# A change to a kernel

A Trainium2 kernel in raw Bass. Each change is traced through the code before it is run; then its result is given, and at the end why.

## The inputs

From the reference program:

~~~python
D_MODEL = 1024
BATCH = 1
SEQ = 256
DEPTH = 2
DEC_BATCH = 8
DEC_SEQ = 4
PAST_LEN = 2048
PAGE_SIZE = 128
N_MIXERS = 4
GROUP_W = D_MODEL // N_MIXERS
MIX_W = N_MIXERS * GROUP_W
HEAD_DIM = 64
N_HEADS = GROUP_W // HEAD_DIM
SSM_STATE = 64
SSM_GROUPS = 2
CONV_W = 4
D_FF = ((8 * D_MODEL // 3 + 127) // 128) * 128
CHUNK = 64
EPS = 1e-6
ROPE_BASE = 10000.0
RET_IN = 4 * GROUP_W
SSM_CONV_CH = GROUP_W + 2 * SSM_GROUPS * SSM_STATE
SSM_IN = GROUP_W + SSM_CONV_CH + N_HEADS
GDN_CONV_CH = 3 * GROUP_W
GDN_IN = GDN_CONV_CH + GROUP_W + 2 * N_HEADS
MLSTM_IN = 4 * GROUP_W + 2 * N_HEADS
IN_DIM = RET_IN + SSM_IN + GDN_IN + MLSTM_IN
kernel_name = "hymba_four_recurrent_group_decoder_step"
~~~

The reference program's inputs, by name, type and shape:

~~~text
x_prompt: float32 [1, 256, 1024]
x_sample: float32 [8, 4, 1024]
state_ret: float32 [2, 8, 4, 64, 64]
state_ssm: float32 [2, 8, 4, 64, 64]
state_ssm_conv: float32 [2, 8, 3, 512]
state_gdn: float32 [2, 8, 4, 64, 64]
state_gdn_conv: float32 [2, 8, 3, 768]
state_mlstm_C: float32 [2, 8, 4, 64, 64]
state_mlstm_n: float32 [2, 8, 4, 64]
state_mlstm_m: float32 [2, 8, 4]
w_in: float32 [2, 1024, 3860]
w_out: float32 [2, 1024, 1024]
norm_sandwich: float32 [2, 6, 1024]
ffn_w_gate: float32 [2, 2, 1024, 2816]
ffn_w_up: float32 [2, 2, 1024, 2816]
ffn_w_down: float32 [2, 2, 2816, 1024]
ret_norm: float32 [2, 256]
ssm_conv_w: float32 [2, 4, 512]
ssm_conv_b: float32 [2, 512]
ssm_dt_bias: float32 [2, 4]
ssm_A_log: float32 [2, 4]
ssm_D: float32 [2, 4]
ssm_norm: float32 [2, 256]
gdn_conv_w: float32 [2, 4, 768]
gdn_dt_bias: float32 [2, 4]
gdn_A_log: float32 [2, 4]
gdn_norm: float32 [2, 256]
mlstm_i_bias: float32 [2, 4]
mlstm_f_bias: float32 [2, 4]
mlstm_norm: float32 [2, 256]
~~~

## The kernel

This version passes the check below. Parts that the changes do not touch are left out, as marked.

~~~python
from contextlib import ExitStack
import numpy as np
import concourse.bass as bass
from concourse import mybir
F32 = mybir.dt.float32
F32R = mybir.dt.float32r
ALU = mybir.AluOpType
ACT = mybir.ActivationFunctionType
AX = mybir.AxisListType.X
P = 128
D = 1024
KT = D // P
SEQ = 256
DEPTH = 2
# ... lines 15 to 17 left out
T = SEQ + NS
H, HD = 4, 64
GW = 256
FF = 2816
FT = FF // P
# ... lines 23 to 39 left out
NPT = 30
# ... lines 41 to 47 left out
RING = 4
SLOT = KT * 256
DOWN = (8, 8, 6)
PAIRS = FT // 2
FFN_SLOTS = 2 * PAIRS + 4 * len(DOWN)
N_IN = len(BLOCKS)
POS_FFN = (0, FFN_SLOTS + N_IN + 4)
POS_IN = FFN_SLOTS
POS_OUT = POS_IN + N_IN
N_POS = 2 * FFN_SLOTS + N_IN + 4
POSITIONS = N_POS + 1
assert POSITIONS % RING == 0
PER_SLOT = POSITIONS // RING
H_CREDIT = 2
Y_CREDIT = 4
# ... lines 63 to 107 left out
    pos = np.concatenate([np.arange(SEQ), PAST + np.arange(NS) % LS]).astype(np.float32)
# ... lines 109 to 194 left out
def trunk_kernel(nc, I, O):
    ctx = ExitStack()
    with ctx:
# ... lines 198 to 203 left out
        def sem(name):
            if name not in named:
                named[name] = ctx.enter_context(nc.semaphore(name))
            return named[name]
# ... lines 208 to 211 left out
        big, bigR = sb2("big", [P, NPT, T])
        y, yR = sb2("y", [P, KT, T])
        ring, ringR = sb2("ring", [P, RING, SLOT])
        rrow = sb("rrow", [P, T])
        lnr = sb("lnr", [P, T])
        ssum = sb("ssum", [P, T])
        sq = sb("sq", [P, 2, T])
        sg = sb("sg", [P, 2, T])
# ... lines 220 to 241 left out
        low, lowR = (v[:, 0:FT * T].rearrange("p (k t) -> p k t", k=FT) for v in (arena, arenaR))
# ... lines 243 to 252 left out
        def part(flat, at, *shape):
# ... lines 254 to 275 left out
        sine3 = part(onfin, 0, 3, T)
        er = sb("er", [P, 6, P + NS])
        accB, accC, prodB = (er[:, :, :].rearrange("p a n -> p (a n)")[:, n * T:(n + 1) * T] for n in range(3))
# ... lines 279 to 284 left out
        urow = sb("urow", [P, T])
        r2row = sb("r2row", [P, T])
        mL, mPv = urow[0:H, :], r2row[0:H, :]
        mR = rrow[0:H, :]
        eI = aH
        eD = mPv
        mm = sb("mm", [H, DEPTH, NB])
# ... lines 292 to 296 left out
        kb = sq
        ctmp = part(arena, NC * (3 + SEQ) + NC * NB * (3 + LS), NC, NB, LS)
        C4 = sg[:, :, :].rearrange("p a t -> p (a t)")[:, 0:NC * NS].rearrange("p (c b t) -> p c b t", c=NC, b=NB)
# ... lines 300 to 303 left out
        whigh, whighR = sb2("whigh", [P, 2, SLOT])
        Snat = part(whigh[:, 1, :], 0, 2, NB, HD)
        KX = part(whigh[:, 0, :], 0, 2, NB * HD)
        XX = sb("XX", [P, 2, 8, HD])
        tmask = part(lastTf, 0, 2, 4, HD)
        at_full = part(xPf, 0, 2, 2, 2, P)
# ... lines 310 to 316 left out
        KW = {"gdn": KWg, "ssd": part(xPf, 1808, 3, H, HD), "ret": part(lastTf, 512, 3, H, HD)}
        KW["ml"] = KW["ret"]
        V = {"gdn": Vg, "ssd": part(xPf, 1040, 3, H, HD), "ret": part(onfin, 0, 3, H, HD), "ml": Vm}
        DT = {"gdn": DTg, "ssd": part(yflat, 0, 2, 2, 2, P), "ret": part(yflat, 1024, 2, 2, 2, P),
              "ml": part(whigh[:, 0, :], 1024, 2, 2, 2, P)}
        DT2 = {"gdn": DT2g, "ssd": yflat[:, 2048:2048 + NS], "ret": yflat[:, 2048 + P:2048 + P + NS], "ml": DT2m}
        QX = {"gdn": part(xSf, 0, H, 4, NS), "ret": part(hdnf, 0, H, 4, NS), "ssd": part(hdnf, 2 * T, H, 4, NS),
              "ml": part(hdnf, 6 * T, H, 4, NS)}
        SX = {"gdn": Sx0, "ret": part(xPf, 0, 4, H, HD), "ssd": part(hdnf, 4 * T, 4, H, HD), "ml": Sx1}
        VW2 = ssum[:, 0:HD]
# ... lines 327 to 331 left out
        ps = ctx.enter_context(nc.psum_tensor("ps", [P, 8, 512], F32))
# ... lines 333 to 335 left out
        ident, ones, bdones = C("ident"), C("ones"), C("bdones")
# ... lines 337 to 369 left out
        QT = {"gdn": 0, "ssd": 11, "ret": 14, "ml": 22}
# ... lines 371 to 376 left out
        LOW = [VTL["ret"], VTL["ret"] + 1, VTL["ssd"], VTL["ssd"] + 1, VTL["gdn"], VTL["gdn"] + 1, QT["gdn"], QT["gdn"] + 1]
        def pair(ap, n0, n1):
            return ap[:, n0:n1, :].rearrange("p k t -> p (k t)")
# ... lines 380 to 402 stand in the diff
                if 0 <= n < 2 * PAIRS:
                    return (up_used if n % 2 else gate_used)(l, f, n // 2)
                if 2 * PAIRS <= n < FFN_SLOTS:
                    mp, part = divmod(n - 2 * PAIRS, 3)
                    if part < 2:
                        return sem("down_part_done"), l * 16 + f * 8 + 2 * mp + part + 1
                    return sem("post_product_done"), l * 24 + 16 * f + 2 * mp + 2
            if pos < POS_OUT:
                return sem("proj_done"), l * NPT + 2 * (pos - POS_IN) + 2
            return sem("post_product_done"), l * 24 + 8 + 2 * (pos - POS_OUT) + 2
# ... lines 413 to 419 left out
        def _(sp):
            def hold(s, v):
                sp.wait_ge(s, v)
                sp.sem_inc(sem("sp_held"), 1)
            def load(l, pos, rows, src, free=None):
                if free is None:
                    if pos >= RING:
                        free = used(l, pos - RING)
                    elif l:
                        free = used(l - 1, POSITIONS - RING + pos if pos < RING - 1 else POSITIONS - RING - 1)
                    else:
                        free = sem("y_done"), Y_CREDIT
                hold(*free)
                s = pos % RING
                sp.dma_start(ring[:, s, 0:rows * 256].rearrange("p (k n) -> p k n", k=rows),
                             src).then_inc(w_in_s[s], 16)
            def ffn(l, f):
# ... lines 437 to 439 left out
                pos = POS_FFN[f]
# ... lines 441 to 452 left out
                for mp in range(4):
                    for part, n in enumerate(DOWN):
                        load(l, pos + 3 * mp + part, n, wdd[:, 8 * part:8 * part + n, 256 * mp:256 * mp + 256])
            def mixer_states(l):
# ... lines 457 to 469 left out
                hold(sem("state_last"), when("state_last", l, "ret"))
                store_last("p_ret", S1["ret"])
                hold(sem("sadd_read"), when("sadd_read", l, "ret"))
                store_samples("s_ret", SX["ret"], sem("stored_ret"))
                hold(sem("state_last"), when("state_last", l, "gdn"))
                store_last("p_gdn", S1["gdn"])
                hold(sem("sadd_read"), when("sadd_read", l, "gdn"))
                store_samples("s_gdn", SX["gdn"], sem("mixers_stored"))
                hold(sem("sadd_read"), when("sadd_read", l, "ssd"))
                for h in range(H):
                    sp.dma_start(O["s_ssm"][bass.ds(l, 1), :, h].rearrange("o b d e -> d (o b) e"), Snat[rows(h % 2), h // 2])\
                        .then_inc(sem("stored_ssd"), 16)
# ... lines 482 to 485 left out
            for l in range(DEPTH):
# ... lines 487 to 491 left out
                for i in range(4):
                    load(l, POS_OUT + i, KT, wo[:, :, 256 * i:256 * i + 256])
# ... lines 494 to 505 left out
        def _(pe):
            def mm(out, lhsT, rhs, start=True, stop=True, **k):
                return pe.matmul(out, lhsT, rhs, start=start, stop=stop, **k)
            def tr(out, in_):
                return pe.transpose(out, in_, ident[0:in_.shape[0], 0:in_.shape[0]])
            def hold(s, v):
                pe.wait_ge(s, v)
                pe.sem_inc(sem("pe_held"), 1)
            def slot_ready(l, pos, j=0):
                hold(sem("weights_split"), l * N_POS + pos + 1 + j * 4)
            hdnR = hdn[:, :, :].bitcast(F32R)
            def first(l, tr, base, outs, dones):
                def cols(k, t):
                    return slice(k * 256 + t * P, k * 256 + t * P + P)
                def part(k):
# ... lines 521 to 526 left out
                slot_ready(l, base)
                for k in range(KT):
                    hold(sem("hdn_high"), tr * 8 + k + 1)
                    part(k)
# ... lines 531 to 546 left out
                slot_ready(l, base + 1)
# ... lines 548 to 551 left out
            def product(out, pos, t, rows, xh, xl, start=True, stop=True, order=range(KT)):
                wl, wh = ringR[:, pos % RING], high(pos)
                cols = [slice(k * 256 + t * P, k * 256 + t * P + P) for k in range(rows)]
                for k in range(rows):
                    mm(out, wh[:, cols[k]], xh[:, k, :], start and k == 0, False)
                for k in range(rows):
                    mm(out, wl[:, cols[k]], xh[:, k, :], False, False)
                for k in range(rows):
                    g = mm(out, wh[:, cols[k]], xl[:, order[k], :], False, stop and k == rows - 1)
                return g
# ... lines 562 to 573 left out
            def ffn(l, f):
                post = 2 * f
                tile = l * 44 + f * 22
                def pair(pos, tile0, j):
                    for n, done in enumerate(("gate_done", "up_done")):
                        slot_ready(l, pos + n, j)
                        for t in range(2):
                            hold(sem("h_done" if n else "silu_done"), tile0 + t + 1)
                            product(ps[:, 2 * t + n, 0:T], pos + n, t, KT, hdnR, yR)\
                                .then_inc(sem(done), 1)
                base = POS_FFN[f]
                hold(sem("silu_done"), tile + 2)
                hold(sem("h_done"), tile + 2)
                first(l, 3 * l + 2 * f, base, [[ps[:, 2 * t + n, 0:T] for t in range(2)] for n in range(2)],
                      ("gate_done", "up_done"))
                with pe.Fori(0, PAIRS // 2) as j:
# ... lines 590 to 617 stand in the diff
                    n = mm(ps[:, 4, 0:T], ones, y[:, k, :], k == 0, k == KT - 1)
                n.then_inc(sem("norm_sum"), 1)
            marks = {}
            def mark(ins, kind, l, *key):
# ... lines 622 to 624 left out
            def need(kind, l, *key):
                hold(sem(kind), when(kind, l, *key))
            def out_part(l, m, mixers):
                wl, wh = ringR[:, POS_OUT % RING], high(POS_OUT)
                bank = BANK1[m]
                for x_ in mixers:
                    need("mixed_ready", l, x_)
                    if x_ == "ret":
                        hold(sem("y_done"), l * 24 + 8 + m + 1)
                    for k in (OUT_T[x_], OUT_T[x_] + 1):
                        c = slice(k * 256 + m * P, k * 256 + m * P + P)
                        mm(ps[:, bank, 0:T], wh[:, c], hdnR[:, k, :], x_ == "ret" and k == 0, False)
                        mm(ps[:, bank, 0:T], wl[:, c], hdnR[:, k, :], False, False)
                        g = mm(ps[:, bank, 0:T], wh[:, c], bigR[:, LOW[k], :], False, x_ == "ml" and k == KT - 1)
                return g
            def mixers(l):
                l1 = l + 1
                def tile(i):
                    hold(sem("proj_read"), l * NPT + i - 1)
                    if i % 2 == 0:
                        slot_ready(l, POS_IN + i // 2)
                    product(ps[:, i % 2, 0:T], POS_IN + i // 2, i % 2, KT, hdnR, yR).then_inc(sem("proj_done"), 1)
# ... lines 647 to 663 left out
                def cumulated():
# ... lines 665 to 671 left out
                    mm(tb[:, 0, :], ones, G[:, 0, :])
                    mm(tb[:, 1, :], ones, G[:, 1, :])
# ... lines 674 to 679 left out
                def qk_norms():
# ... lines 681 to 683 left out
                    for n in range(4):
                        g = mm(ps[:, 4 + n, 0:T], bdones, (sg, sq)[n // 2][:, n % 2, :])
# ... lines 686 to 815 left out
                    tiles = (KTL[m],) if m == "ssd" else (KTL[m], KTL[m] + 1)
# ... lines 817 to 869 left out
                def dups(m, bank):
# ... lines 871 to 874 left out
                    for h in range(H):
                        b, a = (h // 2, h % 2) if m == "ssd" else (h % 2, h // 2)
                        src = qi[:, a, P:] if m == "ssd" else big[:, QT[m] + a, SEQ:T]
# ... lines 878 to 955 left out
                def weights_sum(c, bank):
# ... lines 957 to 978 left out
                    g.then_inc(sem("den_done"), 1)
# ... lines 980 to 1017 left out
                def after(kind, *key):
                    need(kind, l, *key)
# ... lines 1020 to 1073 left out
                dups("gdn", 6)
# ... lines 1075 to 1088 left out
                after("qx_ready", "gdn")
# ... lines 1090 to 1108 left out
                dups("ret", 0)
# ... lines 1110 to 1123 left out
                after("qx_ready", "ret")
# ... lines 1125 to 1134 left out
                after("state_last", "ret")
# ... lines 1136 to 1144 left out
                after("sadd_read", "ret")
                sums("ret", (0, 1))
                turn("ml", (0, 1), 4, 5)
                after("raw_made", "ssd", 0)
                out("ssd", 1, 6)
                hold(sem("snat_read"), l * 2 + 2)
                dups("ssd", 7)
                after("out_root", "ret")
                after("state_last", "gdn")
# ... lines 1154 to 1159 left out
                after("raw_made", "ssd", 1)
                out("ssd", 2, 6)
                after("sadd_read", "gdn")
# ... lines 1163 to 1167 left out
                after("raw_made", "ssd", 2)
                after("qx_ready", "ssd")
# ... lines 1170 to 1172 left out
                after("state_last", "ssd")
# ... lines 1174 to 1178 left out
                after("out_root", "gdn")
                sums("ssd", (2,))
                hold(sem("ssd_state_read"), l1)
                dups("ml", 0)
                out("ml", 0, 3)
                after("state_first", "ml")
                after("sadd_read", "ssd")
                weights_sum(0, 7)
                out("ml", 1, 4)
# ... lines 1188 to 1205 stand in the diff
                hold(sem("last_ready"), 2 * l1)
                for t in range(NC):
                    g = tr(ps[0:27, (4, 5, 7)[t // 4], (t % 4) * P:(t % 4 + 1) * P], last[:, t, :])
                g.then_inc(sem("last_turned"), 1)
            for l in range(DEPTH):
# ... lines 1211 to 1215 left out
                for i in range(1, 4):
                    slot_ready(l, POS_OUT + i)
                    for t in range(2):
                        m = 2 * i + t
                        hold(sem("y_done"), l * 24 + 8 + m + 1)
                        product(ps[:, BANK1[m % 4], 0:T], POS_OUT + i, t, KT, hdnR, bigR, order=LOW)\
# ... lines 1222 to 1226 left out
            pe.wait_ge(sem("y_done"), 24 * DEPTH + Y_CREDIT)
            for k in range(KT):
                pe.wait_ge(sem("x_done"), 24 * DEPTH + k + 1)
# ... lines 1230 to 1233 left out
        def _(act):
            A = act.activation
            n_chain = [0]
            def link(l, ins):
                n_chain[0] += 1
                ins.then_inc(sem("act_chain"), 1)
                act.wait_ge(sem("act_chain"), n_chain[0])
            act.sem_inc(sem("y_done"), Y_CREDIT)
            act.sem_inc(sem("silu_done"), H_CREDIT)
# ... lines 1243 to 1250 left out
            def upper(l, pos, rows=KT, free=None, j=0):
                s, v = ring_pos(l, pos)
                act.wait_ge(w_in_s[s], v + j * 16)
                if free:
                    act.wait_ge(*free)
# ... lines 1256 to 1262 stand in the diff
                    A(hdn[:, k, :].bitcast(F32R), y[:, k, :], ACT.Copy).then_inc(sem("hdn_high"), 1)
            def logs():
                act.preload_act_table_set("natural_log_exp_and_others")
            def root(l, src, out, done):
                link(l, A(lnr[:, :], src, ACT.Ln, bias=epsc[:, :], scale=1.0 / D))
                A(out, lnr[:, :], ACT.Exp, scale=-0.5).then_inc(sem(done), 1)
            def norm_first():
# ... lines 1270 to 1274 left out
                act.wait_ge(sem("norm_sum"), 1)
# ... lines 1276 to 1278 left out
            def between(l, post, after):
                tr = 3 * l + post
                act.wait_ge(sem("norm_sum"), tr + 2)
                root(l, ps[:, 4, 0:T], rrow[:, :], "rrow_ready")
                if tr == 3 * DEPTH - 1:
# ... lines 1284 to 1288 left out
            def products(l, post, ms):
                for m in ms:
                    g = gpost[:, l, post, m:m + 1]
# ... lines 1292 to 1299 stand in the diff
            def ffn(l, f):
                base = POS_FFN[f]
                def silus(i0):
                    for t in range(2):
                        act.wait_ge(sem("gate_done"), i0 + t + 1)
                        act.wait_ge(sem("h_done"), i0 + t - 1 + H_CREDIT)
                        A(sg[:, t, :], ps[:, 2 * t, 0:T], ACT.Silu).then_inc(sem("silu_done"), 1)
                act.preload_act_table_set("silu_and_others")
                i0 = l * 2 * FT + f * FT
                upper(l, base + 2)
                silus(i0)
                upper(l, base + 3, free=up_used(l, f, 0))
                with act.Fori(0, PAIRS // 2) as j:
                    for t in range(2):
                        silus(i0 + 2 + j * 4 + 2 * t)
                        upper(l, base + 2 * t + 4, free=gate_used(l, f, j * 2 + t + 1), j=j)
                        upper(l, base + 2 * t + 5, free=up_used(l, f, j * 2 + t + 1), j=j)
                logs()
                pos = base + 2 * PAIRS
                for mp in range(4):
                    for part, rows in enumerate(DOWN):
                        n = 3 * mp + part
                        if n >= 2:
                            upper(l, pos + n, rows, used(l, pos + n - 2))
                    if mp:
                        products(l, 2 * f, (2 * mp - 2, 2 * mp - 1))
                if f == 0:
                    next_upper(l, POS_IN)
                elif l + 1 < DEPTH:
# ... lines 1329 to 1335 left out
            def need(kind, l, *key):
                act.wait_ge(sem(kind), when(kind, l, *key))
            def mixers(l):
                l1 = l + 1
                def evacuate(i):
                    act.wait_ge(sem("proj_done"), l * NPT + i + 1)
                    src = ps[:, i if i < 4 else i % 2, 0:T]
                    if i in CONV_T:
                        ct = CONV_T.index(i)
                        A(big[:, i, 0:SEQ], src[:, 0:SEQ], ACT.Identity, bias=cbias[:, ct:ct + 1], scale=taps[:, ct, 3:4])
                        A(xP[:, ct, 3:], src[:, 0:SEQ], ACT.Copy)
                        g = A(xS[:, ct, :, 3:], src[:, SEQ:].rearrange("p (b t) -> p b t", t=LS), ACT.Copy)
                    elif i in (6, 7, 20, 21):
                        g = A(big[:, i, :], src, ACT.Silu)
                    elif i >= 28:
                        g = A(big[:, i, :], src, ACT.Tanh, scale=0.5)
                    elif i in (16, 17, 24, 25):
                        g = A(big[:, i, :], src, ACT.Copy, scale=HD ** -0.5)
                    else:
                        g = A(big[:, i, :], src, ACT.Copy)
# ... lines 1356 to 1368 left out
                def qk_squares():
                    act.wait_ge(sem("conv_silu"), l * NC + 6)
                    act.wait_ge(sem("conv_s_silu"), l * 2 + 1)
                    A(sg[:, :, :], big[:, 0:2, :], ACT.Square)
                    A(sq[:, :, :], big[:, 2:4, :], ACT.Square).then_inc(sem("qk_squared"), 1)
# ... lines 1374 to 1380 left out
                def qk_roots():
                    act.wait_ge(sem("qk_norms_done"), l1)
                    for n in range(4):
                        g = A((sg, sq)[n // 2][:, n % 2, :], ps[:, 4 + n, 0:T], ACT.Ln, bias=epsc[:, :])
                    link(l, g)
                    A(sg[:, :, :], sg[:, :, :], ACT.Exp, scale=-0.5)
                    A(sq[:, :, :], sq[:, :, :], ACT.Exp, scale=-0.5).then_inc(sem("qk_norms_read"), 1)
# ... lines 1388 to 1459 left out
                def square(m):
                    if m in ("ret", "gdn"):
                        need("raw_copied", l, m, 2)
                    elif m == "ssd":
                        act.wait_ge(sem("ssd_gated"), l1)
                    else:
                        need("raw_made", l, m, 2)
                    mark(A(SQ[m], RAW[m], ACT.Square), "out_squared", l, m)
                def roots(m, banks):
# ... lines 1469 to 1477 left out
                    mark(g, "out_root", l, m)
                def mixed_high(m):
                    need("mixed", l, m)
                    if m == "gdn":
                        need("out_done", l, "ssd", 2)
                    ot = OUT_T[m]
                    g = A(hdn[:, ot:ot + 2, :].bitcast(F32R), RAW[m], ACT.Copy)
                    mark(g, "mixed_high", l, m)
# ... lines 1486 to 1489 left out
                def floors(c, bank):
                    act.wait_ge(sem("den_done"), l * 3 + c + 1)
                    o, L = CH[c]
                    A(SQ["ml"][:, :, o:o + L], B(bank, 2, L), ACT.Abs)
                    A(RN["ml"][:, :, o:o + L], ps[:, bank, 256:256 + 2 * L].rearrange("p (t n) -> p t n", t=2), ACT.Exp, scale=-1.0)\
                        .then_inc(sem("floor_ready"), 1)
# ... lines 1496 to 1513 left out
                decay_exps("gdn", 0, 4)
                decay_exps("gdn", 1, 5)
                evacuate(16)
                decay_exps("gdn", 2, 6)
# ... lines 1518 to 1545 left out
                decay_exps("ssd", 0, 6)
                decay_exps("ssd", 1, 7)
# ... lines 1548 to 1550 left out
                decay_exps("ssd", 2, 1)
# ... lines 1552 to 1566 left out
                decay_exps("ml", 0, 4)
                decay_exps("ml", 1, 5)
                mixed_high("ret")
                decay_exps("ml", 2, 1)
                roots("gdn", (2, 3))
                first_state("ml", 4)
# ... lines 1573 to 1589 stand in the diff
                ffn(l, 0)
                between(l, 0, POS_IN + 1)
                mixers(l)
                for i in (2, 3):
                    next_upper(l, POS_OUT + i)
                    products(l, 1, (2 * i - 4, 2 * i - 3))
                next_upper(l, POS_FFN[1])
                products(l, 1, (4, 5, 6, 7))
                between(l, 1, POS_FFN[1] + 1)
# ... lines 1599 to 1609 left out
        def _(dve):
            TT, TS, STT, CP = dve.tensor_tensor, dve.tensor_scalar, dve.scalar_tensor_tensor, dve.tensor_copy
            n_chain = [0]
            def link(l, ins):
                n_chain[0] += 1
                ins.then_inc(sem("dve_chain"), 1)
                dve.wait_ge(sem("dve_chain"), n_chain[0])
            dve.sem_inc(sem("h_done"), H_CREDIT)
            dve.memset(epsc[:, :], EPS)
            dve.memset(gb2[:, :, 12:16], 0.0)
            link(0, dve.memset(ssum[:, :], 0.0))
            for tile in (wghf[:, KT * 20:].bitcast(F32R), wgfR[:, KT * 20:]):
                CP(tile, ssum[:, 0:P - 20])
# ... lines 1623 to 1635 left out
            def upper(out, in_):
                return CP(out, in_)
            def lower(out, in_, high):
                return TT(out, in_, high, ALU.subtract)
            def lower_weights(l, pos, rows=KT, j=0):
                dve.wait_ge(sem("weights_high"), l * N_POS + pos + 1 + j * 4)
                n = rows * 256
                lower(ringR[:, pos % RING, 0:n], ring[:, pos % RING, 0:n], high(pos)[:, 0:n].bitcast(F32)).then_inc(sem("weights_split"), 1)
# ... lines 1644 to 1646 left out
            def low_halves(tr):
                for n in range(2):
                    ks = slice(4 * n, 4 * n + 4)
                    dve.wait_ge(sem("hdn_high"), tr * 8 + 4 * n + 4)
                    lower(yR[:, ks, :], y[:, ks, :], hdn[:, ks, :]).then_inc(sem("hdn_low"), 1)
            def norm_first():
                lower_weights(0, 0)
                dve.wait_ge(sem("norm_sum"), 1)
                dve.wait_ge(sem("r2_ready"), 1)
                CP(s0[:, :], ps[:, 4, 0:T])
                for k in range(KT):
                    normed(0, 0, k)
# ... lines 1659 to 1682 stand in the diff
            def between(l, p, after):
                tr = 3 * l + p
                last = tr == 3 * DEPTH - 1
                dve.wait_ge(sem("rrow_ready"), tr + 1)
                if not last:
                    dve.wait_ge(sem("cross_sum"), tr + 1)
                    link(l, TT(urow[:, :], ps[:, 6, 0:T], rrow[:, :], ALU.mult))
                    link(l, STT(urow[:, :], ps[:, 5, 0:T], 2.0, urow[:, :], ALU.mult, ALU.add))
                    link(l, TT(urow[:, :], urow[:, :], rrow[:, :], ALU.mult))
                    TT(s0[:, :], s0[:, :], urow[:, :], ALU.add).then_inc(sem("sum_ready"), 1)
                for ks in ((k,) for k in range(KT)) if last else ((0,), (1,), (2, 3), (4, 5), (6, 7)):
                    n = len(ks)
                    ys, xs = (v[:, ks[0]:ks[0] + n, :] for v in (y, x))
                    link(l, TT(ys, ys, bc(rrow[:, :], 1, n), ALU.mult))
                    TT(xs, xs, ys, ALU.add).then_inc(sem("x_done"), n)
                    if not last:
                        if ks[0] == 0:
                            dve.wait_ge(sem("r2_ready"), tr + 2)
                        dve.wait_ge(sem("x_done"), KT * (tr + 1) + ks[-1] + 1)
                        for k in ks:
                            normed(tr + 1, 6 * l + 2 * p + 2, k)
                if not last:
                    low_halves(tr + 1)
                    lower_weights((tr + 1) // 3, after)
            def layer_parameters(l):
# ... lines 1708 to 1719 left out
                link(l, upper(wgh[:, :, :].bitcast(F32R), wg[:, :, :]))
                lower(wgR[:, :, :], wg[:, :, :], wgh[:, :, :]).then_inc(sem("layer_params"), 1)
                dve.wait_ge(sem("layer_params"), l1)
            def ffn(l, f):
                base = POS_FFN[f]
                def hidden(i, tile, t):
                    dve.wait_ge(sem("silu_done"), i + 1 + H_CREDIT)
                    dve.wait_ge(sem("up_done"), i + 1)
                    h, hR, highR = (v[:, bass.ds(tile, 1), :].rearrange("p o t -> p (o t)")
                                    for v in (low, lowR, bigR))
                    TT(h, sg[:, t, :], ps[:, 2 * t + 1, 0:T], ALU.mult).then_inc(sem("h_product"), 1)
                    dve.wait_ge(sem("h_product"), i + 1)
                    upper(highR, h).then_inc(sem("h_high"), 1)
                    dve.wait_ge(sem("h_high"), i + 1)
                    lower(hR, h, highR.bitcast(F32)).then_inc(sem("h_done"), 1)
                i = l * 2 * FT + f * FT
                lower_weights(l, base + 2)
# ... lines 1737 to 1740 left out
                lower_weights(l, base + 3)
                with dve.Fori(0, PAIRS // 2) as j:
                    for t in range(2):
                        i = l * 2 * FT + f * FT + j * 4 + 2 * t + 2
                        lower_weights(l, base + 2 * t + 4, j=j)
                        hidden(i, j * 4 + 2 * t + 2, 0)
                        hidden(i + 1, j * 4 + 2 * t + 3, 1)
                        lower_weights(l, base + 2 * t + 5, j=j)
# ... lines 1749 to 1751 left out
                for mp in range(4):
                    for part, rows in enumerate(DOWN):
                        n = 3 * mp + part
                        if n >= 2:
                            lower_weights(l, pos + n, rows)
                    if mp:
                        add_squares(l, 2 * f, 2 * mp - 2)
                        add_squares(l, 2 * f, 2 * mp - 1)
                if f == 0:
                    lower_weights(l, POS_IN)
                elif l + 1 < DEPTH:
                    lower_weights(l + 1, 0)
# ... lines 1764 to 1771 left out
            def need(kind, l, *key):
                dve.wait_ge(sem(kind), when(kind, l, *key))
            def mixers(l):
# ... lines 1775 to 1777 left out
                def weights(n):
                    lower_weights(l, POS_IN + n)
                def conv(ct):
# ... lines 1781 to 1783 left out
                    for j in (0, 1, 2):
                        g = STT(out, xP[:, ct, j:j + SEQ], taps[:, ct, j:j + 1], out, ALU.mult, ALU.add)
# ... lines 1786 to 1789 left out
                def sample_conv(n):
# ... lines 1791 to 1798 left out
                    for j in (1, 2, 3):
                        link(l, TT(cs, xS[:, c0:c1, :, j:j + LS], bcw(j), ALU.mult))
                        link(l, TT(ct, ct, cs, ALU.add))
                    TT(ct, ct, cbias[:, c0:c1].unsqueeze(2).unsqueeze(3).broadcast_to([P, c1 - c0, NB, LS]), ALU.add)\
# ... lines 1803 to 1806 left out
                def gate_logits():
                    dve.wait_ge(sem("gates_turned"), l1)
                    TT(U[:, 0:2, :], B(4, 2, 20), bc(gbias[:, :], 1, 2), ALU.add)
                    link(l, TT(U[0:NS, 2, :], ps[0:NS, 4, 40:60], gbias[0:NS, :], ALU.add))
                    TT(U[:, :, :], U[:, :, :], bc(sign, 1, 3), ALU.mult).then_inc(sem("u_ready"), 1)
                def gate_decays():
                    dve.wait_ge(sem("gate_exps"), l1)
                    link(l, STT(SP[:, :, :], U[:, :, 0:12], 0.0, AB[:, :, :], ALU.max, ALU.add))
# ... lines 1815 to 1848 left out
                def triangle():
# ... lines 1850 to 1859 left out
                    TT(XX[:, 1, :, :], XX[:, 1, :, :], bc(C("id64"), 1, 8), ALU.add).then_inc(sem("xt_first"), 1)
                    dve.wait_ge(sem("gram_done"), l * 2 + 2)
                    need("decay_ready", l, "gdn", 2)
                    TT(at2[:, :], ps[:, 7, 0:NS], DT2["gdn"], ALU.mult).then_inc(sem("at2_ready"), 1)
                    dve.wait_ge(sem("at2_ready"), l1)
                    link(l, TT(XX2[:, 1, :], at2[:, :], level4[:, 0, :], ALU.mult))
                    TT(XX2[:, 1, :], XX2[:, 1, :], C("id32"), ALU.add).then_inc(sem("xt_first"), 1)
# ... lines 1867 to 1885 left out
                def rotate():
# ... lines 1887 to 1890 left out
                    TT(rq[:, 3, :], rq[:, 3, :], lnr[:, :], ALU.add).then_inc(sem("ret_turned"), 1)
# ... lines 1892 to 2028 left out
                def divided(c, bank):
                    need("out_done", l, "ml", c)
                    dve.wait_ge(sem("floor_ready"), l * 3 + c + 1)
# ... lines 2032 to 2035 left out
                    mark(TT(RAW["ml"][:, :, o:o + L], B(bank, 2, L), d, ALU.mult), "raw_made", l, "ml", c)
                def gated(m):
                    need("out_squared", l, m)
# ... lines 2039 to 2042 left out
                def rooted(m):
                    need("out_root", l, m)
# ... lines 2045 to 2051 left out
                def split(m):
                    need("mixed_high", l, m)
                    ot = OUT_T[m]
                    lo = LOW[ot]
                    mark(lower(bigR[:, lo:lo + 2, :], RAW[m], hdn[:, ot:ot + 2, :]), "mixed_ready", l, m)
# ... lines 2057 to 2111 left out
                TT(qi[:, :, :], bc(big[:, QT["ssd"], P:T], 1, 2), er[:, 0:2, :], ALU.mult).then_inc(sem("qi_ready"), 1)
# ... lines 2113 to 2117 left out
                TS(big[:, 28:30, :], big[:, 28:30, :], 0.5, 0.5, ALU.mult, ALU.add)
# ... lines 2119 to 2126 left out
                TS(VW2, V2["ssd"], cols[:, 3:4], None, ALU.mult).then_inc(sem("vw2_ready"), 1)
# ... lines 2128 to 2146 left out
                need("raw_made", l, "ssd", 2)
                TT(RAW["ssd"], RAW["ssd"], big[:, 12:14, :], ALU.mult).then_inc(sem("ssd_gated"), 1)
                keys_in2("ml", 1)
                last_state("ssd", 0)
                probs("ml", (4, 5))
                rooted("gdn")
                dve.wait_ge(sem("ssd_state_turned"), l1)
                CP(fin[:, :, :], B(0, 2, P, rows=HD)).then_inc(sem("ssd_state_read"), 1)
# ... lines 2155 to 2174 stand in the diff
                    g = CP(lastT[0:27, 4 * n:4 * n + w, :].rearrange("p c n -> p (c n)"), ps[0:27, (4, 5, 7)[n], 0:w * P])
                g.then_inc(sem("last_read"), 1)
            TS(gpost[:, :, 0:3:2, :], gn[:, :, 1::4, :], 0.5, None, ALU.mult)
            CP(gpost[:, :, 1, :], gn[:, :, 3, :])
            for l in range(DEPTH):
# ... lines 2180 to 2189 left out
                for i in range(2, 4):
                    lower_weights(l, POS_OUT + i)
# ... lines 2192 to 2195 left out
                lower_weights(l, POS_FFN[1])
                between(l, 1, POS_FFN[1] + 1)
# ... lines 2198 to 2202 left out
        def _(pool):
            dma = pool.dma_start
            def hold(s, v):
                pool.wait_ge(s, v)
                pool.sem_inc(sem("pool_held"), 1)
# ... lines 2208 to 2210 left out
            for l in range(DEPTH):
# ... lines 2212 to 2222 left out
            for n, c0 in enumerate((DT0, GAB0, MIF0 + H, GAB0 + H, MIF0)):
                for l in range(DEPTH):
# ... lines 2225 to 2234 left out
            for l in range(DEPTH):
# ... lines 2236 to 2250 left out
                def need(kind, *key):
                    hold(sem(kind), when(kind, l, *key))
# ... lines 2253 to 2284 left out
                hold(sem("m_tok_read"), l1)
                dma(O["p_mm"][bass.ds(l, 1), 0], mt[P - 1:P, 1, :]).then_inc(sem("rest_stored"), 16)
                dma(O["s_mm"][bass.ds(l, 1)].rearrange("o b h -> (o b) h"), mt[LS - 1:NS:LS, 2, :]).then_inc(sem("rest_stored"), 16)
# ... lines 2288 to 2302 stand in the diff
                        .then_inc(sem("rest_stored"), 16)
                    dma(O["s_mn"][bass.ds(l, 1), b].rearrange("o h d -> d (o h)").unsqueeze(2), Sx1[half, b // 2, :, HD:])\
                        .then_inc(sem("rest_stored"), 16)
# ... lines 2306 to 2315 left out
                hold(sem("stored_ssd"), l1 * 64)
# ... lines 2317 to 2325 left out
for _p, _b in (("p", 1), ("s", NB)):
    _OUTS |= {f"{_p}_ret": (DEPTH, _b, H, HD, HD), f"{_p}_ssm": (DEPTH, _b, H, HD, HD),
              f"{_p}_ssm_conv": (DEPTH, _b, 3, SSM_CH), f"{_p}_gdn": (DEPTH, _b, H, HD, HD),
              f"{_p}_gdn_conv": (DEPTH, _b, 3, GDN_CH), f"{_p}_mC": (DEPTH, _b, H, HD, HD),
              f"{_p}_mn": (DEPTH, _b, H, HD), f"{_p}_mm": (DEPTH, _b, H)}
# ... lines 2331 to 2347 left out
~~~

## The check

Each version is built for the chip and then run in the instruction-level simulator with its race detector on. The run must end, and the outputs must be finite and agree with the reference within bounds. A version can fail by a data race, a semaphore race, a deadlock, NaN or inf, wrong values, a read of memory that it has not written, or a refusal by the build. The simulator fills memory that was never written with NaN and refuses most reads of bytes that still belong to an earlier tile.

## Change 1, to the kernel above

~~~diff
--- before.py
+++ after.py
@@ -380,23 +380,32 @@
         RAW = {m: big[:, VTL[m]:VTL[m] + 2, :] for m in MIX}
         SQ = {"gdn": sq[:, :, :], "ret": big[:, 16:18, :], "ssd": big[:, 10:12, :], "ml": big[:, 24:26, :]}
         RN = {"gdn": sg[:, :, :], "ret": big[:, 14:16, :], "ml": big[:, 22:24, :]}
-        BANK1 = (3, 6, 0, 2)
+        BANK1 = (2, 0, 3, 6)
+        DOWN_BANK = (4, 5, 2, 3, 0, 1, 2, 3)
+        DOWN_H = (8, 16, FT)
         def slot_of(m, b, a):
             return 2 * b + a if m == "ssd" else 2 * a + b
         def rows(b):
             return slice(b * HD, (b + 1) * HD)
         def toks(h):
             return slice(h * NS, (h + 1) * NS)
-        BANKS = {"ret": (0, 1, 4, 5), "gdn": (0, 1, 2, 3), "ssd": (6, 7), "ml": (0, 2, 4, 5)}
+        BANKS = {"ret": (0, 1, 4, 5), "gdn": (0, 1, 2, 3), "ssd": (6, 7), "ml": (3, 6, 4, 5)}
         whead = bigR[:, 22:NPT, :].rearrange("p k t -> p (k t)")
+        wout = bigR[:, 10:18, :].rearrange("p k t -> p (k t)")
         HEAD = (POS_FFN[0], POS_IN, POS_FFN[1])
         def high(pos):
+            if pos == POS_OUT:
+                return wout
+            if POS_OUT < pos < POS_FFN[1]:
+                return whighR[:, (pos - POS_OUT) % 2]
             return whead if pos in HEAD else whighR[:, pos % 2]
         w_in_s = [sem(f"weights_loaded_{s}") for s in range(RING)]
         def gate_used(l, f, pair):
             return sem("gate_done"), l * 2 * FT + f * FT + pair * 2 + 2
         def up_used(l, f, pair):
             return sem("up_done"), l * 2 * FT + f * FT + pair * 2 + 2
+        def added(l, post, m):
+            return (l * 3 + post) * (KT - 1) + m
         def used(l, pos):
             for f in range(2):
                 n = pos - POS_FFN[f]
@@ -590,28 +599,38 @@
                     for t in range(2):
                         pair(base + 2 + 2 * t, tile + 2 + j * 4 + 2 * t, j)
                 pos = base + 2 * PAIRS
-                hold(sem("h_done"), l * 44 + f * 22 + 22 + H_CREDIT)
                 for mp in range(4):
                     for part, nk in enumerate(DOWN):
+                        if mp == 0:
+                            hold(sem("h_done"), l * 44 + f * 22 + DOWN_H[part] + H_CREDIT)
                         slot_ready(l, pos + 3 * mp + part)
                         ks = slice(8 * part, 8 * part + nk)
                         for t in range(2):
                             m = 2 * mp + t
                             if part == 0:
                                 hold(sem("y_done"), l * 24 + post * 8 + m + 1)
-                            d = product(ps[:, m % 4, 0:T], pos + 3 * mp + part, t, nk, bigR[:, ks], lowR[:, ks],
+                            d = product(ps[:, DOWN_BANK[m], 0:T], pos + 3 * mp + part, t, nk, bigR[:, ks], lowR[:, ks],
                                         part == 0, part == 2)
                             if part == 2:
                                 d.then_inc(sem("post_product_done"), 1)
                         if part < 2:
                             d.then_inc(sem("down_part_done"), 1)
             def norm_sums(l, post):
-                pe.wait_ge(sem("squares_added"), l * 24 + post * 8 + 8)
-                mm(ps[:, 4, 0:T], ones, ssum[:, :]).then_inc(sem("norm_sum"), 1)
-                if l * 3 + post < 3 * DEPTH - 1:
-                    pe.wait_ge(sem("sums_added"), l * 24 + post * 8 + 8)
-                    mm(ps[:, 6, 0:T], ones, accC)
-                    mm(ps[:, 5, 0:T], ones, accB).then_inc(sem("cross_sum"), 1)
+                s, n = added(l, post, KT - 1), l * 24 + post * 8 + KT
+                more = l * 3 + post < 3 * DEPTH - 1
+                pe.wait_ge(sem("squares_added"), s)
+                mm(ps[:, 4, 0:T], ones, ssum[:, :], True, False)
+                if more:
+                    pe.wait_ge(sem("sums_added"), s)
+                    mm(ps[:, 6, 0:T], ones, accC, True, False)
+                    mm(ps[:, 5, 0:T], ones, accB, True, False)
+                pe.wait_ge(sem("squared"), n)
+                mm(ps[:, 4, 0:T], ones, sq[:, 1, :], False, True).then_inc(sem("norm_sum"), 1)
+                if more:
+                    pe.wait_ge(sem("crossed"), n)
+                    mm(ps[:, 5, 0:T], ones, prodB, False, True)
+                    pe.wait_ge(sem("y_done"), n + Y_CREDIT)
+                    mm(ps[:, 6, 0:T], ones, sg[:, 1, :], False, True).then_inc(sem("cross_sum"), 1)
             def norm_first():
                 for k in range(KT):
                     pe.wait_ge(sem("x_squared"), k + 1)
@@ -1188,18 +1207,20 @@
                 weights_sum(1, 6)
                 after("probs_ready", "ml", 2)
                 state("ml", 1, 5)
-                after("raw_made", "ml", 0)
                 out("ml", 2, 1)
+                hold(sem("floor_ready"), l * 3 + 1)
                 weights_sum(2, 7)
+                slot_ready(l, POS_OUT)
+                after("out_root", "ssd")
+                after("qx_ready", "ml")
+                out_part(l, 0, ("ret",))
                 after("raw_made", "ml", 1)
                 after("state_last", "ml")
-                after("out_root", "ssd")
                 sample_add("ml")
                 after("raw_made", "ml", 2)
                 sums("ml", (1, 7))
-                slot_ready(l, POS_OUT)
-                for t in range(2):
-                    out_part(l, t, ("ret", "gdn", "ssd"))
+                out_part(l, 0, ("gdn", "ssd"))
+                out_part(l, 1, ("ret", "gdn", "ssd"))
                 for t in range(2):
                     out_part(l, t, ("ml",)).then_inc(sem("post_product_done"), 1)
                 after("sadd_read", "ml")
@@ -1256,7 +1277,13 @@
                 A(high(pos)[:, 0:rows * 256], ring[:, s, 0:rows * 256], ACT.Copy)\
                     .then_inc(sem("weights_high"), 1)
             def next_upper(l, pos):
-                upper(l, pos, free=used(l, pos - 2) if pos >= 2 and pos not in HEAD and pos - 2 not in HEAD else None)
+                if POS_OUT + 2 < pos < POS_FFN[1] + 2 and pos not in HEAD:
+                    free = used(l, POS_OUT + 1 if pos < POS_FFN[1] else POS_OUT + 2)
+                elif pos == POS_OUT + 2:
+                    free = None
+                else:
+                    free = used(l, pos - 2) if pos >= 2 and pos not in HEAD and pos - 2 not in HEAD else None
+                upper(l, pos, free=free)
             def upper_hdn(tr):
                 for k in range(KT):
                     act.wait_ge(sem("hdn_full"), tr * 8 + k + 1)
@@ -1292,8 +1319,8 @@
                     n = l * 24 + post * 8 + m
                     act.wait_ge(sem("post_product_done"), n + 1)
                     if m >= 2:
-                        act.wait_ge(sem("sums_added"), n - 1)
-                    src = ps[:, BANK1[m % 4] if post == 1 else m % 4, 0:T]
+                        act.wait_ge(sem("sums_added"), added(l, post, m) - 1)
+                    src = ps[:, BANK1[m % 4] if post == 1 else DOWN_BANK[m], 0:T]
                     A(sq[:, m % 2, :], src, ACT.Square).then_inc(sem("squared"), 1)
                     A(y[:, m, :], src, ACT.Copy, scale=g).then_inc(sem("gained"), 1)
                     A(sg[:, m % 2, :], src, ACT.Square, scale=g).then_inc(sem("y_done"), 1)
@@ -1573,17 +1600,17 @@
                 square("ssd")
                 roots("ssd", (2,))
                 mixed_high("gdn")
+                upper(l, POS_OUT)
+                mixed_high("ssd")
                 floors(0, 7)
                 floors(1, 6)
-                mixed_high("ssd")
+                act.wait_ge(sem("stored_ssd"), l1 * 64)
+                upper(l, POS_OUT + 1)
                 floors(2, 7)
-                act.wait_ge(sem("stored_ssd"), l1 * 64)
-                upper(l, POS_OUT)
                 square("ml")
                 roots("ml", (1, 7))
                 mixed_high("ml")
                 need("sadd_done", l, "ml")
-                upper(l, POS_OUT + 1)
             for l in range(DEPTH):
                 if l == 0:
                     norm_first()
@@ -1659,24 +1686,26 @@
                 low_halves(0)
                 lower_weights(0, 1)
             def add_squares(l, p, m):
-                n = l * 24 + 8 * p + m
-                more = l * 3 + p < 3 * DEPTH - 1
-                dve.wait_ge(sem("squared"), n + 1)
-                if m == 0:
-                    g = CP(ssum[:, :], sq[:, 0, :])
-                else:
-                    dve.wait_ge(sem("squares_added"), n)
-                    g = TT(ssum[:, :], ssum[:, :], sq[:, m % 2, :], ALU.add)
-                g.then_inc(sem("squares_added"), 1)
+                n, s = l * 24 + 8 * p + m, added(l, p, m)
+                if m < KT - 1:
+                    dve.wait_ge(sem("squared"), n + 1)
+                    if m == 0:
+                        g = CP(ssum[:, :], sq[:, 0, :])
+                    else:
+                        dve.wait_ge(sem("squares_added"), s)
+                        g = TT(ssum[:, :], ssum[:, :], sq[:, m % 2, :], ALU.add)
+                    g.then_inc(sem("squares_added"), 1)
                 dve.wait_ge(sem("gained"), n + 1)
                 if m > 1:
-                    dve.wait_ge(sem("sums_added"), n)
+                    dve.wait_ge(sem("sums_added"), s)
                 TT(accB if m == 0 else prodB, y[:, m, :], x[:, m, :], ALU.mult).then_inc(sem("crossed"), 1)
+                if m == KT - 1:
+                    return
                 dve.wait_ge(sem("y_done"), n + 1 + Y_CREDIT)
                 if m == 0:
                     CP(accC, sg[:, 0, :]).then_inc(sem("sums_added"), 1)
                 else:
-                    dve.wait_ge(sem("sums_added"), n)
+                    dve.wait_ge(sem("sums_added"), s)
                     TT(accC, accC, sg[:, m % 2, :], ALU.add)
                     dve.wait_ge(sem("crossed"), n + 1)
                     TT(accB, accB, prodB, ALU.add).then_inc(sem("sums_added"), 1)
@@ -2155,20 +2184,20 @@
                 sample_state("ssd")
                 probs2("ml", 1)
                 decayed("ml")
+                lower_weights(l, POS_OUT)
                 split("gdn")
                 rooted("ssd")
                 masked_queries("ml", 0)
                 split("ssd")
+                lower_weights(l, POS_OUT + 1)
                 divided(0, 3)
                 last_state("ml", 5)
                 divided(1, 4)
                 divided(2, 1)
-                lower_weights(l, POS_OUT)
                 gated("ml")
                 rooted("ml")
                 split("ml")
                 sample_state("ml")
-                lower_weights(l, POS_OUT + 1)
                 dve.wait_ge(sem("last_turned"), l1)
                 for n in range(3):
                     w = min(4, NC - 4 * n)
@@ -2288,15 +2317,15 @@
                 need("sadd_done", "gdn")
                 keys_spread("ml")
                 hold(sem("ml_decS_read"), l1)
-                hold(sem("den_done"), 3 * l1)
+                need("out_squared", "ml")
                 decayed("ml")
-                need("state_last", "ml")
+                need("sadd_read", "ml")
+                hold(sem("gate_done"), l * 2 * FT + FT + 4)
                 for a in range(2):
                     dma(O["p_mC"][bass.ds(l, 1), 0, 2 * a:2 * a + 2].rearrange("o h d e -> (o h d) e"),
                         S1["ml"][:, a, 0:HD]).then_inc(sem("rest_stored"), 16)
                     dma(O["p_mn"][bass.ds(l, 1), 0, 2 * a:2 * a + 2].rearrange("o h d -> (o h d)").unsqueeze(1),
                         S1["ml"][:, a, HD:]).then_inc(sem("rest_stored"), 16)
-                need("sadd_read", "ml")
                 for b in range(NB):
                     half = rows(b % 2)
                     dma(O["s_mC"][bass.ds(l, 1), b].rearrange("o h d e -> d (o h) e"), Sx1[half, b // 2, :, 0:HD])\
~~~

### Trace

1. Hunks in order.
- H1: `BANK1` becomes (2,0,3,6). New `DOWN_BANK`, `DOWN_H`, `added()`. `BANKS["ml"]` becomes (3,6,4,5). `wout` is `big` tiles 10..17 and holds the high weights of POS_OUT; POS_OUT+1..3 use `whigh[(pos-POS_OUT)%2]`.
- H2 (PE ffn): `h_done` wait per part, down banks, `norm_sums` takes the m=7 terms directly.
- H3 (PE mixers tail): `raw_made ml 0` wait replaced by `floor_ready`; early `out_part(l,0,("ret",))`.
- H4 (ACT): `next_upper` frees.
- H5 (ACT `products`): new count and banks.
- H6 (ACT): `upper(POS_OUT)` and `upper(POS_OUT+1)` earlier.
- H7 (DVE `add_squares`): seven adds per post.
- H8 (DVE): `lower_weights` earlier.
- H9 (Pool): new holds.

2. Constants. FT=22, PAIRS=11, FFN_SLOTS=34. NPT=30 gives N_IN=15, POS_IN=34, POS_OUT=49, POS_FFN[1]=53, N_POS=87; POSITIONS=88 divides by 4. NS=32, T=288. `wout` is 8×288=2304 elements, enough for 2048.

3. Down banks, mp=0 (banks 4, 5). Part 0 holds `h_done` ≥ base+8+2, so `big`/`low` tiles 0..7 are done; part 1 needs 16; part 2 needs 22. Are banks 4 and 5 free? They were last read by ACT `root` (bank 4) and DVE `between` (5, 6) or `CP(s0, ps[:,4])`. DVE runs those before `normed`, ACT then makes `hdn_high`, and PE holds on it in `first`. Free.

4. mp=1 writes banks 2, 3, mp=2 banks 0, 1: the gate/up banks. PE has passed `h_done` ≥ base+22+2 at mp=0 part 2, which covers every `hidden` and, through `silu_done`, every Silu. mp=3 reuses banks 2, 3: `y_done` ≥ base+m+1 with credit 4 means products up to m-4 are done; m=6 covers 2, m=7 covers 3. The increment sits on the third activation reading `src`. Closed.

5. Deadlock in the early down start? PE part 0 needs `weights_split` of pos 22; `lower_weights(base+2t+4)` for j=4, t=1 is 6+16=22, issued before the last `hidden` pair; pos 23 follows it. ACT `upper(pos+2)` waits `down_part_done`, which PE now gives earlier. No cycle.

6. Counts in `add_squares`. `squares_added` and `sums_added` rise seven times per post. For l=0, p=0: m=1 waits `squares_added` ≥1; m=6 waits ≥6 and makes 7; PE waits `added(0,0,7)`=7. For l=1, p=2: s=35+7=42, and six posts give 42. `squared`, `crossed`, `y_done` keep eight per post; PE waits n=8, and `y_done` ≥ 8+4. ACT for m≥2 waits `sums_added` ≥ base+m-1, covering adds 0..m-2; m=7 needs 6, so `sq[:,1]`, `sg[:,1]` of m=5 have been read. DVE m=7 waits s=base+7 before overwriting `prodB`.

7. New PE reads of `sq[:,1]`, `prodB`, `sg[:,1]`: who overwrites them next? `cross_sum` is on the last matmul, and the Trainium skill, TensorE page, states that matmuls complete in program order. DVE `between` waits `cross_sum`, then `normed`, `hdn_high`, gate matmuls, Silu into `sg`: transitively ordered. `er` and `sq` writes in the mixers follow the same chain. The last post reads only `sq` and nothing follows. Each group has its own bank (4, 5, 6), so interleaved start flags do not clear each other. Banks 4, 5 held down outputs m=0, 1; `squares_added` ≥7 implies `squared` of m=6, issued on ACT after products 0, 1, and DVE waited `y_done` for them. Post 1 bank 6 holds m=3 and m=7 under the new `BANK1`.

8. Bank 6 in post 1. `BANK1[7%4]`=6, so the m=7 product lands in bank 6 and ACT reads it three times in `products(l,1,(4,5,6,7))`. In `norm_sums(l,1)` PE issues `mm(ps[:, 6, 0:T], ones, accC, True, False)` after only `squares_added` ≥ s and `sums_added` ≥ s, with s=`added(l,1,7)`=14 for l=0. That count is reached when DVE finishes m=6: it waited `squared`, `gained` and `y_done` for m=6 only. The waits that cover m=7, `squared` ≥ n and `y_done` ≥ n+4, come after this matmul. `more` holds for post 1 on both layers (1<5, 4<5). Before the change `sums_added` ≥ base+8 implied `y_done` for m=7, and bank 6 held m=5.

9. Does timing or another wait close it? ACT issues m=7's Square, Copy, Square right after m=6's third activation, once `post_product_done` of m=7 arrives. PE reaches `norm_sums` directly after issuing product 7. Product 7 takes 24 matmuls, during which ACT handles m=6 and DVE its adds; so `sums_added`=14 is reached around the time product 7 completes. PE then issues the bank 4 matmul and the bank 6 matmul while ACT begins three reads of bank 6. No semaphore links ACT's m=7 reads to that write. The call of `norm_sums(l,1)` is in left-out lines 1222 to 1226; before the change no added wait was needed there, and the diff adds none. The Trainium skill, PSUM page, states that a TensorE write and a ScalarE read on one bank and quadrant collide. This is an unordered write-after-read.

10. Posts 0 and 2: `DOWN_BANK[7]`=3, `DOWN_BANK[6]`=2, so banks 4, 5, 6 are not in use by m=7. Only post 1 is exposed, and it comes after the mixers of layer 0.

11. Earlier places, mixers tail. `wout` overlays `SQ["ssd"]` (10:12), the ssd gate (12:14), `RN["ret"]`, `SQ["ret"]`. ACT writes it after `roots("ssd")` and `mixed_high("gdn")`: `square("ssd")` waited `ssd_gated`, `roots` follows the PE sums; DVE `rooted("ret")` precedes `mixed_high("ret")`. PE reads of ssd tiles 10, 11 precede `sums("ssd")`. Closed on the printed lines. `out_part(l,0,("ret",))` writes bank 2 after `out_root ssd`, the reader of bank 2, and its group stays open while `sample_add("ml")` uses banks 3, 6, 4, 5. Bank 3 follows `raw_made ml 1`, which DVE marks after `divided(0,3)`; bank 6 was read by `floors(1,6)`, covered by `floor_ready`. Bank 0 for t=1: `masked_queries("ml",0)` covered by `qx_ready`.

12. `weights_sum(2,7)` now waits `floor_ready` ≥ 3l+1, the read of bank 7 by `floors(0,7)`. `whigh[:,1]` for POS_OUT+1 follows `stored_ssd`. POS_OUT+2 goes to `whigh[:,0]` with no free; it follows `need("sadd_done","ml")`, covering KX and `DT["ml"]`. POS_OUT+3 frees on POS_OUT+1; pos 54 (`whigh[:,0]`) on POS_OUT+2. Order of `weights_high`/`weights_split` increments stays by position. Product m=2 into bank 3 against DVE `sample_state("ml")`: `lower_weights(POS_OUT+2)` covers m≥4, but m=2 needs only `slot_ready(POS_OUT+1)`; PE's `after("sadd_read","ml")` precedes it and closes it.

13. Pool: `gate_done` ≥ 44l+26 is reached in ffn f=1; whether a left-out wait on `rest_stored` precedes it is not printed.

14. Forecast: the PE write to bank 6 in `norm_sums(0,1)` is unordered against ACT's reads of product m=7 on every schedule, so the race detector should report a PSUM data race there; no earlier fault shows in the printed lines.

Verdict before the run: it fails with a data race (chance of passing: 10 in 100).

### Result

The version failed with a data race.

~~~text
PsumBankConflict: PSUM bank conflict (core 0): Activation READ(ps) and the earlier PE WRITE(ps) both use PSUM bank 6, partitions 0-31, and nothing orders them: the earlier instruction is PE instruction #3415 and engine Activation is only synchronized with PE instructions through #3413.
Prior Instruction I-3981 :  PE Matmult wait:S[sums_added]>=14 out=[dt.float32@ps_set+3072:[[4096, 128], [1, 288]]] in=[dt.float32@er_set+288:[[960, 128], [1, 288]], dt.float32@cst_set+128:[[4163, 128], [1, 128]]] start_tensor_calc=True stop_tensor_calc=False tile_size=(128, 128) tile_position=(0, 0) 
Current Instruction I-9793 : ACT Activation wait:S[sums_added]>=13 out=[dt.float32@sq_set+288:[[576, 128], [1, 288]]] in=[dt.float32@ps_set+3072:[[4096, 128], [1, 288]], 0, 1, 0] func=ActivationFunctionType.Square  update:S[squared]++1
~~~

## Trying a fix

Steps 8 and 9 found it: PE #3415, holding only `sums_added` >= 14, writes `accC` sums to bank 6 before the Activation's m=7 Square (`sums_added` >= 13) reads it. Start that group after `y_done`; keeping `BANK1` leaves the mixer banks alone. Banks 4 and 5 need no change.

~~~diff
--- before.py
+++ after.py
@@ -623,5 +623,4 @@
                 if more:
                     pe.wait_ge(sem("sums_added"), s)
-                    mm(ps[:, 6, 0:T], ones, accC, True, False)
                     mm(ps[:, 5, 0:T], ones, accB, True, False)
                 pe.wait_ge(sem("squared"), n)
@@ -631,4 +630,5 @@
                     mm(ps[:, 5, 0:T], ones, prodB, False, True)
                     pe.wait_ge(sem("y_done"), n + Y_CREDIT)
+                    mm(ps[:, 6, 0:T], ones, accC, True, False)
                     mm(ps[:, 6, 0:T], ones, sg[:, 1, :], False, True).then_inc(sem("cross_sum"), 1)
             def norm_first():
~~~

`y_done` reaches n + `Y_CREDIT` only with the third Activation read of product 7, so both bank 6 matmuls now follow all three. No count changes, and those reads wait for nothing that these matmuls produce, so no cycle arises. `accC` stays intact until `cross_sum`. The remaining risk is a fault hidden later: the second FFN, layer 1, or the new Pool hold on `gate_done`, whose surroundings are partly left out. Chance of passing: 79 in 100.

The patched version passed the check.

The run confirms that starting the `accC` group after `y_done` cures the race in the simulator; the patched version was not run on a chip. Posts 0 and 2, where product 7 is in bank 3, now wait too and give up starting that matmul early; a wait for post 1 alone would do.

## Why change 1 failed

The rule is the Trainium skill's, PSUM page: two engines on one bank and quadrant need a semaphore between them, whatever bytes they touch. Before the change the wait was `sums_added` ≥ 16 in that post, given after `y_done` of m=7, and bank 6 held m=1 and m=5. A chip can be harmed too (not run), since nothing orders the pair: overlap raises `PSUM_COLLISION`, and a write landing first replaces product 7 before ACT reads it.

The trace in hindsight. Step 8 decided it, with the right bank, matmul and count; step 9 found no closing wait. Step 9 leaves out ACT's own wait for `sums_added` ≥ 13 before the m=7 Square; DVE meets it with m=5, so it does not order the bank 6 matmul. The result settles step 9's doubt about the left-out call of `norm_sums`: no wait there orders the pair. The patched version keeps the Pool holds, so step 13's doubt produced no deadlock in the simulator. Step 2's `N_IN`=15 was inferred. Step 7's "nothing follows" and steps 11 and 12 rested on left-out bodies (`sample_add`, `sums`, `roots`, `masked_queries`); in step 11 bank 6 is covered through `raw_made ml 1`, since PE's own `floor_ready` hold covers `floors(0, 7)` alone.

To carry over. When a change moves a matmul ahead of the last term of a loop or lowers a wait's count, list what the matmul's PSUM bank holds on the final trip under the new bank table, and confirm that the remaining wait covers every reader of it.
